# A change to a kernel

A Trainium2 kernel in raw Bass. Each change is traced through the code before it is run; then its result is given, and at the end why.

## The inputs

From the reference program:

~~~python
D_MODEL = 1024
BATCH = 1
SEQ = 256
DEPTH = 1
CHUNK = 64
D_MIX = D_MODEL
ATTN_HEADS = 8
ATTN_KV_HEADS = 2
HEAD_DIM = 64
ATTN_GROUP = ATTN_HEADS // ATTN_KV_HEADS
WINDOW = 128
WIN_CHUNKS = WINDOW // CHUNK
BAND = (WIN_CHUNKS + 1) * CHUNK
D_ATTN = ATTN_HEADS * HEAD_DIM
D_KV = ATTN_KV_HEADS * HEAD_DIM
POOL_WINDOWS = (2, 4, 8, 16)
POOL_GROUPS = len(POOL_WINDOWS)
D_POOL = D_MIX - D_ATTN
POOL_GROUP_DIM = D_POOL // POOL_GROUPS
D_IN = D_ATTN + 2 * D_KV + D_POOL
REL_BUCKETS = 32
REL_MAX_DIST = 128
PEER_KEYS = 128
PEER_EXPERTS = PEER_KEYS * PEER_KEYS
PEER_HEADS = 8
PEER_TOPK = 16
PEER_QDIM = 256
PEER_HALF = PEER_QDIM // 2
PEER_TOKEN_BLOCK = 128
EPS = 1e-6
NEG_INF = -1e30
N_HEADS = 8
HEAD_DIM_2 = D_MODEL // N_HEADS
ATTN_WIDTH = N_HEADS * HEAD_DIM_2
ROT_DIM = HEAD_DIM_2 // 4
ROPE_THETA = 500000.0
MOBA_BLOCK = 256
MOBA_TOPK = 3
Q_CHUNK = 32
LRU_WIDTH = D_MODEL
LRU_BLOCKS = 4
LRU_BLOCK_WIDTH = LRU_WIDTH // LRU_BLOCKS
CONV_WIDTH = 4
LRU_C = 8.0
def setup_inputs(seed=0):
    out = dict(first_inputs(seed))
    for name, value in second_inputs(seed + 1).items():
        if name != "x":
            out[name + "_2"] = value
    return out
def setup_inputs(seed=0):
    import zlib
    import numpy as np
    out = dict(_drawn_inputs(seed))
    spreads = {}
    factors = {'norm1_g': 3.441,
     'q_norm_g': 8.0,
     'k_norm_g': 8.0,
     'attn_sinks': 8.0,
     'pool_scale': 11.863,
     'norm2_g': 56.696,
     'b_rg_a_2': 64.0,
     'b_rg_i_2': 64.0,
     'rel_bias': 3.382,
     'attn_pre_norm_2': 6.232,
     'attn_post_norm_2': 32.027,
     'conv_b_2': 43.223,
     'mlp_pre_norm_2': 28.8,
     'mlp_post_norm_2': 33.855}
    for name, (base, spread) in spreads.items():
        noise = np.random.default_rng([zlib.crc32(name.encode()), seed]).standard_normal(out[name].shape)
        drawn = base * np.exp(spread * noise) if base else spread * noise
        out[name] = jnp.asarray(drawn.astype(out[name].dtype))
    for name, factor in factors.items():
        out[name] = (out[name] * factor).astype(out[name].dtype)
    return out
~~~

## The kernel

This version passes the check below. Parts that the changes do not touch are left out, as marked.

~~~python
import itertools
import math
from contextlib import ExitStack
import numpy as np
import concourse.bass as bass
from concourse import mybir
F32 = mybir.dt.float32
F32R = mybir.dt.float32r
U32 = mybir.dt.uint32
ALU = mybir.AluOpType
ACT = mybir.ActivationFunctionType
AX = mybir.AxisListType.X
P = 128
SEQ = 256
NT = SEQ // P
D = 1024
NC_ = D // P
EPS = 1e-6
NEG = -1e30
FLT_LOW = -3.0e38
HEADS = 8
KV = 2
HD = 64
QK_COLS = (HEADS + KV) * HD
CHUNK = 64
REL_LO = -(P + P - 1)
REL_N = 384
POOL_WINDOWS = (2, 4, 8, 16)
PH = 8
TOPK = 16
NKEYS = 128
SLOTS = NT * TOPK
TOPK_STAGES = 16
ROT = 32
HD2 = 128
RING = 4
SPLIT = 4
AHEAD = 3
QUERIES_FIRST = 2
LAST = 6
SLOTS_PER_QUERY = 8
LATE_FROM = 20
RESIDUAL_AT = 99
FIRST_QUERY_SLOTS = (12, 16)
GRING = 8
APART = 2
FIRST_LO_DVE = 2
SOFTPLUS = 26
W_Q, W_KV, W_P, W_OUT, W_PQ = 0, 4, 6, 10, 18
W_X2, W_QK2, W_G2, W_V2, W_GATES = 34, 42, 58, 66, 74
SPLIT_LATE = W_PQ + QUERIES_FIRST + 2
PRIOR = {13: 5, 14: 6, 15: 7, 16: 4, 17: 9, 18: 8, 19: 9, 20: 12, 21: 13, 22: 14, 23: 15, 24: 16}
OWN_HOME = (8, 9, 10, 11, 12, 114, 115)
W_BA, W_BL, W_OUT2, W_MLP, W_END = 90, 98, 106, 114, 178
HELD = range(W_X2 - 4, W_X2)
F_P, F_PQ, F_X2, F_QK2, F_RG, F_G2, F_GATES = 0, 2, 18, 26, 42, 58, 66
F_BA, F_BL, F_UP = 82, 90, 98
C_N1, C_PS, C_AP, C_CW, C_CB, C_BA, C_BI, C_LAM, C_MP, C_QG, C_N2, C_END = 0, 8, 12, 20, 52, 60, 68, 76, 84, 92, 94, 102
def turn_of(n):
    return n if n < HELD[0] else n - len(HELD)
def bc(ap, axis, n):
    a = ap.unsqueeze(axis)
    shape = list(a.shape)
    shape[axis] = n
    return a.broadcast_to(shape)
def topk_at(h, t):
    return (2 * h + t if h < 2 else h + 2) * TOPK_STAGES
def gates_at(h, t):
    return 2 * h + t + 1 if h < 2 else h + 3
def xn_at(k, t, half=1):
    return 1 + 2 * t + half if k == 1 else 5 if t == 0 else 6 + half
PAIR_BANKS = {(1, 0): (0, 1, 4, 5), (2, 1): (2, 3, 6, 7), (3, 1): (4, 5, 6, 7)}
def group_of(k, t):
    return 2 if (k, t) in PAIR_BANKS else 4
def turned_at(k, t, c):
    return 8 * k + 4 * t + c // 2 + 1
def operand_at(k, t, c):
    return turned_at(k, t, c)
def p_at(b, t, hh=0):
    return 4 + t if b else 1 if t == 0 else 2 + hh
HALVES = [slice(0, 512), slice(512, 1024)]
PARTS = [(2, 1), (3, 0), (3, 1), (4, 0), (4, 1)]
def part_at(r, t):
    return 2 * PARTS.index((r, t))
def norm_at(r, t):
    return 2 * r + t
def build(nc, A, out):
    ctx = ExitStack()
    with ctx:
# ... lines 90 to 93 left out
        ps = ctx.enter_context(nc.psum_tensor("ps", [P, 8, 512], F32))
        def banks(b, n=1):
            return ps[:, b:b + n, :].rearrange("p b n -> p (b n)")
        ring = sb("ring", [P, RING, 1024])
        held = sb("held", [P, len(HELD), 1024])
        x = sb("x", [P, NT, D])
        xn = sb("xn", [P, NT, D])
# ... lines 101 to 103 left out
        with nc.sbuf_tensor("arena", [P, 16384], F32) as arena:
# ... lines 105 to 108 left out
        with nc.sbuf_tensor("arena2", [P, 6144], F32) as arena2:
# ... lines 110 to 115 left out
        row_gain = sb("row_gain", [P, D])
# ... lines 117 to 130 left out
        rinv = sb("rinv", [P, NT])
# ... lines 132 to 137 left out
        def view(buf, at, *dims):
            n = math.prod(dims)
            names = " ".join(f"d{i}" for i in range(len(dims)))
            return buf[:, at:at + n].rearrange(
                f"p ({names}) -> p {names}", **{f"d{i}": v for i, v in enumerate(dims)})
        qk_ss, qk_root = acts[:, 0:20], acts[:, 20:40]
        qk_inv = view(acts, 40, 2, 10)
        qk_eps = acts[:, 60:62]
        new_ssq, new_mean = acts[:, 60:62], acts[:, 62:64]
        mx, negm, den, sinkm = (view(gel, 16 * i, NT, HEADS) for i in range(4))
        qn = view(arena, 0, NT, 5, P)
        qk_sq = view(arena, 1280, NT, QK_COLS)
        q_pool = view(arena, 2048, NT, 4, P)
        rel_tab = view(arena, 2560, REL_N)
        pp = view(arena, 3072, 4, SEQ)
        band = view(arena, 4096, 4, SEQ + P)
        pool_w = view(arena, 5632, 4, P)
        qT = view(arena, 6144, NT, 4, P)
        kT = view(arena, 7168, SEQ)
        v1 = view(arena, 7424, NT, KV, 2, HD)
        qpT = view(prob, 2048, 2, 2, SEQ)
        uv_ring = view(arena, 0, GRING, 2 * D)
        uv_at = (2, 1, 0, 3, 4, 5, 6, 7)
        q_rows = [view(arena, 3072, SEQ), view(prob, 2560, SEQ)]
        q0T = [view(arena, 3328, 2, P), qpT[:, 0, :, P:SEQ]]
        onehot = view(arena, 12288, REL_N)[0:32]
        projT = view(arena, 0, 48, SEQ)
        rg_w = view(arena, 12288, 4, 1024)
        v2 = xn
        sc_all = view(arena2, 0, PH, 4 * NKEYS)
        subk = view(arena2, 4096, 2 * PH, NKEYS)
        xc = view(arena2, 0, 8, SEQ)
        Rg = view(arena2, 2048, 8, SEQ)
        Ig = view(arena2, 4096, 8, SEQ)
        rope_cos = bias[0:ROT, 0, :]
        rope_sin = bias[0:ROT, 1, :]
        swapped = [projT[0:ROT, 16:24, :], prob[0:ROT, 0:2048].rearrange("p (h s) -> p h s", h=8)]
        a_buf = projT[:, 16:24, :]
        a_sq = view(arena, 12288, 8, SEQ)
        hid = projT[:, 0:8, :]
        def prob_group(b, g):
            if b == 0 and g < 4:
                return arena[:, 512 * g:512 * g + 512]
            if b == 0:
                return prob[:, 512 * g - 2048:512 * g - 1536]
            if g < 4:
                return arena[:, 2048 + 512 * g:2560 + 512 * g]
            return bias[:, 2 * g - 8:2 * g - 6, :].rearrange("p a b -> p (a b)")
        bias_flat = bias[:].rearrange("p h k -> p (h k)")
        sc_head0 = bias_flat[:, 0:512]
        scw2 = view(bias_flat, 512, 4, NKEYS)
        cand = view(bias_flat, 1024, NT, 256)
        cand2 = view(bias_flat, 1536, NT, 256)
        diag = view(prob, 0, GRING, P)
        eq = view(prob, 1024, 4, TOPK, TOPK)
        vals = sb("vals", [P, NT, 2, TOPK])
        ixu = sb("ixu", [P, 4, TOPK], U32)
        ixf = sb("ixf", [P, 4, TOPK])
        best = sb("best", [P, NT, TOPK])
        posu = sb("posu", [P, NT, TOPK], U32)
        poshl = sb("poshl", [P, NT, 2, TOPK], U32)
        posf = sb("posf", [P, NT, 2, TOPK])
        dec = sb("dec", [P, NT, 2, TOPK])
        idx_all = sb("idx_all", [P, PH, SLOTS], U32)
        nbest = sb("nbest", [P, NT])
        ex = sb("ex", [P, 2, NT, TOPK])
        exs = sb("exs", [P, 2, NT])
        exr = sb("exr", [P, 2, NT])
        gates = sb("gates", [P, 2, SLOTS])
        wts = sb("wts", [P, 2 * SLOTS])
        rel_dram = nc.dram_tensor("rel_scratch", (HEADS, REL_N), F32).ap()
        x_ld = [sem(f"x_ld{t}") for t in range(NT)]
        x_half, qk_eps_done = sem("x_half"), sem("qk_eps_done")
        cols_ld, sinks_ld, pool_ld, row_ld, cst_ld, subk_ld = map(
            sem, ("cols_ld", "sinks_ld", "pool_ld", "row_ld", "cst_ld", "subk_ld"))
        rel_st, bias_ld, out_st = map(sem, ("rel_st", "bias_ld", "out_st"))
        w_ready = [sem(f"w_ready{i}") for i in range(RING)]
        held_ld = [sem(f"held_ld{i}") for i in range(len(HELD))]
        w_used, w_hi, w_lo, rgw_ld = map(sem, ("w_used", "w_hi", "w_lo", "rgw_ld"))
# ... lines 217 to 219 left out
        sq_done, root_done, inv_done = map(sem, ("sq_done", "root_done", "inv_done"))
        new_mean_step = sem("new_mean_step")
        part_sq, gained_done, first_half_done = map(sem, ("part_sq", "gained_done", "first_half_done"))
# ... lines 223 to 253 left out
        gt_step, merged_done, sums_done = sem("gt_step"), sem("merged_done"), sem("sums_done")
# ... lines 255 to 262 left out
        def small(k, t):
            at = 448 + 16 * k + 8 * t
            return banks(7)[:, at:at + HEADS]
# ... lines 266 to 268 left out
        def split_pair(n):
            if n in (W_P + 2, W_P + 3):
                return pq_hl[:, n - W_P - 2]
            if n in (W_PQ, W_PQ + 1):
                return pq_hl[:, n - W_PQ]
            if n in (W_OUT, W_OUT + 1):
                return late_hl[:, n - W_OUT]
            if n in (W_OUT + 2, W_PQ + 2) or n >= W_MLP and (n - W_MLP) % 16 == 0:
# ... lines 277 to 282 left out
        def raw(n):
            at = held[:, n - HELD[0], :] if n in HELD else ring[:, turn_of(n) % RING, :]
            return at.rearrange("p (c n) -> p c n", n=P)
# ... lines 286 to 291 left out
        def turn_cols(n, count):
            at = n % (2 * SLOTS)
            return slice(at, at + count)
# ... lines 295 to 302 left out
        def _(sp_):
            sp_.dma_start(x[:, 0, 0:512], A["x"][:, 0, 0:512]).then_inc(x_half, 16)
            sp_.dma_start(x[:, 0, 512:D], A["x"][:, 0, 512:D]).then_inc(x_ld[0], 16)
# ... lines 306 to 313 left out
            for n in range(RING, HELD[0]):
# ... lines 315 to 318 left out
                if n == W_PQ + 5:
# ... lines 320 to 324 left out
                if n == 12:
                    sp_.dma_start(row_gain[:], A["norm2_g"].broadcast_to([P, D])).then_inc(row_ld, 16)
# ... lines 327 to 329 left out
            with sp_.Fori(0, (W_END - W_X2) // RING) as j:
                for s in range(RING):
                    n = W_X2 + s
                    sp_.wait_ge(w_lo, j * RING + (n - RING + 1))
                    at = turn_of(n) % RING
                    sp_.dma_start(ring[:, at, :], A["weights"][j * RING + n]).then_inc(w_ready[at], 16)
        @block.gpsimd
        def _(pool):
# ... lines 338 to 356 left out
            for n in range(FIRST_LO_DVE, W_PQ + QUERIES_FIRST):
                split_lo(n)
            def gather(h, c):
# ... lines 360 to 362 left out
                if n >= PH * SLOTS - APART:
                    pool.indirect_dma_start(uv_slot(n)[:, 0:D], None, A["peer_u"],
# ... lines 365 to 370 left out
            for h in range(PH):
                for c in range(SLOTS):
# ... lines 373 to 384 left out
                    if h == 0 and c == 4:
                        pool.wait_ge(w_used, W_OUT + 2)
                    if h == 0 and c == 6:
                        pool.wait_ge(w_used, W_OUT + 8)
                    gather(h, c)
            for k in range(APART):
                c = SLOTS - APART + k
                pool.indirect_dma_start(uv_slot(PH * SLOTS - APART + k)[:, D:2 * D], None, A["peer_v"],
# ... lines 393 to 407 left out
            with pool.Fori(0, (W_END - W_MLP) // 16) as i:
# ... lines 409 to 411 left out
        def _(act):
# ... lines 413 to 415 left out
            def square_sum(t, src):
                act.activation(xn[:, t, :], src, ACT.Square, accum_out=ssq[:, t:t + 1]).then_inc(sq_done, 1)
# ... lines 418 to 425 left out
            def square_root(r, t):
                act.wait_ge(sq_done, norm_at(r, t) + 1)
# ... lines 428 to 431 left out
                if (r, t) in PARTS:
                    act.wait_ge(part_sq, part_at(r, t) + 2)
                    eps = part_eps[:, t:t + 1]
                act.activation(root[:, t:t + 1], ssq[:, t:t + 1], ACT.Sqrt, bias=eps,
                               scale=1.0 / D).then_inc(root_done, 1)
            def first_half_square(r, t, src):
                act.activation(xn[:, t, 0:512], src, ACT.Square, accum_out=part_ssq[:, t:t + 1]).then_inc(part_sq, 1)
                act.wait_ge(part_sq, part_at(r, t) + 1)
                act.activation(part_eps[:, t:t + 1], part_ssq[:, t:t + 1], ACT.Identity,
                               bias=mlp_eps[:, t:t + 1] if r == 4 else eps_col[:],
                               scale=1.0 / D).then_inc(part_sq, 1)
            def second_half_square(t, src):
                act.activation(xn[:, t, 512:D], src, ACT.Square, accum_out=ssq[:, t:t + 1]).then_inc(sq_done, 1)
            def split_hi(n, i=None, step=8):
                def at(value, scale):
# ... lines 447 to 449 left out
                else:
                    act.wait_ge(w_ready[turn_of(n) % RING], at(16 * (turn_of(n) // RING + 1), step // RING * 16))
                if n >= SPLIT and n not in OWN_HOME:
                    act.wait_ge(w_used, at(PRIOR.get(n, n - SPLIT) + 1, step))
# ... lines 454 to 480 left out
            act.wait_ge(root_done, norm_at(0, 1) + 1)
# ... lines 482 to 489 left out
            act.wait_ge(w_used, W_KV + 2)
# ... lines 491 to 493 left out
            for t in range(NT):
                act.wait_ge(inv_done, norm_at(0, t) + 1)
                for half in range(2):
                    i = act.activation(v1[:, t, :, half, :], banks(6 + t)[:, P:2 * P].rearrange("p (k d) -> p k d", d=HD),
                                       ACT.Identity, scale=rinv[:, t:t + 1])
# ... lines 499 to 507 left out
            def pool_features(g):
                act.wait_ge(w_used, W_P + g + 1)
# ... lines 510 to 552 left out
            def pool_rows_out(t):
                act.wait_ge(pool_mm, t + 1)
                act.activation(q_pool[:, t].rearrange("p a b -> p (a b)"), banks(7 if t else 1), ACT.Identity,
                               scale=rinv[:, t:t + 1]).then_inc(q_pool_done, 1)
# ... lines 557 to 570 left out
            for n in range(W_OUT + 6, W_PQ + QUERIES_FIRST):
# ... lines 572 to 574 left out
            def mix_first_square(t):
# ... lines 576 to 579 left out
                act.activation(half_eps[:, t:t + 1], half_ssq[:, t:t + 1], ACT.Identity, bias=eps_col[:],
                               scale=1.0 / D).then_inc(half_sq, 1)
            def mix_second_square(t):
                act.wait_ge(mix_added, 2 * t + 2)
                act.activation(xn[:, t, 512:D], x[:, t, 512:D], ACT.Square,
                               accum_out=ssq[:, t:t + 1]).then_inc(sq_done, 1)
# ... lines 586 to 590 left out
            def query(m):
                act.wait_ge(w_used, W_PQ + m + 1)
                act.activation(qpT[:, m // 2 % 2, m % 2, :], banks((F_PQ + m) % 2)[:, 0:SEQ],
                               ACT.Identity).then_inc(proj_evac, 1)
            def first_queries(t):
                if t == 0:
                    act.wait_ge(q0_mm, 1)
                else:
                    act.wait_ge(w_used, W_PQ + 2)
# ... lines 600 to 610 left out
            def gate_exps(h, tiles=range(NT)):
                act.wait_ge(tk, topk_at(h, tiles[0]) + 9)
                act.wait_ge(inv_done, norm_at(1, tiles[-1]) + 1)
                if h >= 2:
                    act.wait_ge(gates_done, gates_at(h - 2, 1))
                for t in tiles:
                    act.activation(ex[:, h % 2, t, :], best[:, t, :], ACT.Exp, bias=nbest[:, t:t + 1],
                                   scale=rinv[:, t:t + 1], accum_out=exs[:, h % 2, t:t + 1]).then_inc(ex_done, 1)
            def x2_square(t):
                if t == 0:
                    act.wait_ge(v_used, PH * SLOTS - TOPK)
                    act.activation(xn[:, 0, :], banks(2, 2), ACT.Square, accum_out=ssq[:, 0:1]).then_inc(sq_done, 1)
# ... lines 623 to 666 left out
            for n in range(W_PQ + QUERIES_FIRST, SPLIT_LATE):
# ... lines 668 to 680 left out
            for h in range(PH):
                for p in range(SLOTS // 2):
# ... lines 683 to 687 left out
                    if h == 0 and p == 7:
                        query(QUERIES_FIRST)
                        split_hi(SPLIT_LATE + 2)
                    if h == 0 and p == 9:
                        query(QUERIES_FIRST + 1)
# ... lines 693 to 699 left out
                    m = QUERIES_FIRST + 2 + late
                    if late >= 0 and step == 0 and m < 2 * PH - AHEAD:
                        split_hi(W_PQ + m + AHEAD)
# ... lines 703 to 724 left out
            for m in range(8):
                split_hi(W_X2 + m + AHEAD)
                act.wait_ge(w_used, W_X2 + m + 1)
# ... lines 728 to 738 left out
            for m in range(16):
# ... lines 740 to 742 left out
                if m == 4:
                    act.dma_start(row_gain[:], A["attn_post"].broadcast_to([P, D])).then_inc(row_ld, 16)
# ... lines 745 to 748 left out
                act.wait_ge(w_used, W_QK2 + m + 1)
# ... lines 750 to 782 left out
            act.wait_ge(w_used, W_V2 + 8)
            act.copy(v2[:, 0, :], banks(4, 2)).then_inc(v2_act, 1)
            def gate_evacs(ms):
                for m in ms:
                    split_hi(W_GATES + m + AHEAD)
                    act.wait_ge(w_used, W_GATES + m + 1)
# ... lines 789 to 803 left out
            act.wait_ge(w_used, W_GATES + 16)
# ... lines 805 to 810 left out
            def first_sums(n, t):
                act.wait_ge(sums_done, 3 + 3 * n + 2 * t + 1)
                first_half_square(3 + n, t, banks(4 + 2 * t))
            def second_sums(n, t, last):
                if t == 0:
                    act.wait_ge(sums_done, 3 + 3 * n + 2)
                else:
                    act.wait_ge(w_used, last)
                second_half_square(t, banks(5 + 2 * t))
                square_root(3 + n, t)
            def scaled_eps(t):
# ... lines 822 to 824 left out
                act.activation(new_mean[:, t:t + 1], new_ssq[:, t:t + 1], ACT.Identity, bias=eps_col[:],
                               scale=1.0 / D).then_inc(new_mean_step, 1)
# ... lines 827 to 831 left out
            second_sums(0, 0, W_OUT2 + 8)
            first_sums(0, 1)
            evac_xT(3, 0, C_MP)
            second_sums(0, 1, W_OUT2 + 8)
            split_hi(W_MLP + 2)
            evac_xT(3, 1, C_MP)
            act.dma_start(row_gain[:], A["mlp_post"].broadcast_to([P, D])).then_inc(row_ld, 16)
            def mlp_turn(i):
                for m in range(16):
                    if not isinstance(i, int):
                        split_hi(W_MLP + m + AHEAD, i, 16)
                    elif W_MLP + 16 * i + m + AHEAD < W_END:
                        split_hi(W_MLP + 16 * i + m + AHEAD)
                    if m < 8:
                        act.wait_ge(w_used, i * 16 + (W_MLP + m + 1))
# ... lines 847 to 856 left out
            for t in range(NT):
                first_sums(1, t)
                second_sums(1, t, W_END)
            for t in range(NT):
                for half in range(2):
                    act.wait_ge(post_step, 4 + 2 * t + half + 1)
                    act.dma_start(out[t][:, HALVES[half]], x[:, t, HALVES[half]]).then_inc(out_st, 16)
            act.wait_ge(out_st, 16 * NT * 2)
        @block.vector
        def _(dve):
            def rstd(r, t):
                dve.wait_ge(root_done, norm_at(r, t) + 1)
                dve.reciprocal(rinv[:, t:t + 1], root[:, t:t + 1]).then_inc(inv_done, 1)
                dve.wait_ge(inv_done, norm_at(r, t) + 1)
            def normalised(t, src=None, with_gain=False):
                if with_gain:
                    for half in range(2):
                        at = slice(half * 512, (half + 1) * 512)
                        dve.scalar_tensor_tensor(out=xn[:, t, at], in0=x[:, t, at], scalar=rinv[:, t:t + 1],
                                                 in1=row_gain[:, at], op0=ALU.mult, op1=ALU.mult).then_inc(xn_done, 1)
                else:
                    dve.tensor_scalar(xn[:, t, :], x[:, t, :] if src is None else src, rinv[:, t:t + 1], None,
                                      ALU.mult).then_inc(xn_done, 1)
            def normalised_halves(t, src):
                for at in HALVES:
                    dve.tensor_scalar(xn[:, t, at], src[:, at], rinv[:, t:t + 1], None, ALU.mult).then_inc(xn_done, 1)
# ... lines 883 to 901 left out
            def weight_lo(n):
                if n:
                    dve.wait_ge(w_lo, n)
                dve.wait_ge(w_hi, n + 1)
                pair = split_pair(n)
                dve.tensor_tensor(pair[:, 1], raw(n), pair[:, 0].bitcast(F32), ALU.subtract).then_inc(w_lo, 1)
            evac_xT(0, 0, C_N1, range(0, 4))
            weight_lo(0)
            evac_xT(0, 0, C_N1, range(4, NC_))
            evac_xT(0, 1, C_N1, range(0, 4))
            weight_lo(1)
# ... lines 913 to 915 left out
            for t in range(NT):
                rstd(0, t)
# ... lines 918 to 1012 left out
            def pooled_lo(t):
                dve.wait_ge(pool_evac, 4 * t + 4)
                for g in range(4):
                    at = slice(t * P, (t + 1) * P)
                    dve.scalar_tensor_tensor(out=yT[:, 1, 4 + g, at], in0=banks(1 if t else 6)[:, g * P:(g + 1) * P],
                                             scalar=cols[:, C_PS + g:C_PS + g + 1], in1=yT[:, 0, 4 + g, at].bitcast(F32),
                                             op0=ALU.mult, op1=ALU.subtract).then_inc(pool_lo, 1)
            def heads_lo(t, kv):
# ... lines 1021 to 1023 left out
                for r in range(2):
                    rows = slice(r * HD, (r + 1) * HD)
                    at = (slice(2 * kv, 2 * kv + 2), slice(t * P, (t + 1) * P))
                    i = dve.tensor_tensor(yT[(rows, 1) + at], src[rows, :, r, :],
                                          yT[(rows, 0) + at].bitcast(F32), ALU.subtract)
                i.then_inc(aT_lo, 1)
            def mix_add(t, half):
                if t == 1 and half == 1:
                    dve.wait_ge(w_used, W_OUT + 8)
                else:
                    dve.wait_ge(sums_done, 2 * t + half + 1)
                at = slice(half * 512, (half + 1) * 512)
                dve.tensor_tensor(x[:, t, at], x[:, t, at], banks(4 + 2 * t + half), ALU.add).then_inc(mix_added, 1)
# ... lines 1037 to 1054 left out
            rstd(1, 0)
            normalised(0, with_gain=True)
# ... lines 1057 to 1077 left out
            def topk_stage(h, stage, tiles=(0, 1), ks=slice(0, TOPK)):
# ... lines 1079 to 1113 left out
                elif stage == 7:
# ... lines 1115 to 1117 left out
                    dve.wait_ge(inv_done, norm_at(1, tiles[-1]) + 1)
                    i = dve.scalar_tensor_tensor(out=nbest[:, ts], in0=best[:, ts, 0], scalar=-1.0, in1=rinv[:, ts],
# ... lines 1120 to 1149 left out
                step(3, dve.max_index(posu[:, t, top], best[:, t, top], small))
                dve.tensor_scalar(poshl[:, t, 0, top], posu[:, t, top], 3, None, ALU.logical_shift_right)
                step(4, dve.tensor_scalar(poshl[:, t, 1, top], posu[:, t, top], half - 1, None, ALU.bitwise_and))
                step(5, dve.tensor_copy(posf[:, t, :, top], poshl[:, t, :, top]))
                if h == 0 and t == 0:
                    dve.wait_ge(pT_done, 6)
                step(6, dve.tensor_tensor(eq[:, pair, top, 0:half], bc(posf[:, t, :, top], 3, half),
                                          bc(bc(iota16[:, top], 1, half), 1, 2), ALU.is_equal))
                step(7, dve.tensor_tensor(eq[:, pair, top, 0:half], eq[:, pair, top, 0:half],
                                          bc(ixf[:, pair, top], 2, half), ALU.mult))
                step(8, dve.tensor_reduce(dec[:, t, :, top], eq[:, pair, top, 0:half], AX, ALU.add))
                step(9, decode(h, 5, (t,), slice(1, half) if h == 0 and t == 0 else top))
            def next_eight(h, t, steps):
                for k in steps:
                    if k < 4:
                        topk_stage(h, k + 2, (t,))
                    elif k == 4:
                        dve.wait_ge(tk, topk_at(h, t) + 6)
                        dve.wait_ge(inv_done, norm_at(1, t) + 1)
                        dve.scalar_tensor_tensor(out=nbest[:, t:t + 1], in0=best[:, t, 0:1], scalar=-1.0,
                                                 in1=rinv[:, t:t + 1], op0=ALU.mult, op1=ALU.mult).then_inc(tk, 1)
                        dve.match_replace(cand2[:, t, :], best[:, t, 0:half], cand[:, t, :], FLT_LOW).then_inc(tk, 1)
                    else:
                        topk_stage(h, k + 3, (t,), slice(half, TOPK))
            def make_gates(h, tiles=(0, 1)):
                ts = slice(tiles[0], tiles[-1] + 1)
                n = gates_at(h, tiles[-1])
                dve.wait_ge(ex_done, h * NT + tiles[-1] + 1)
                dve.reciprocal(exr[:, h % 2, ts], exs[:, h % 2, ts]).then_inc(gt_step, 1)
                dve.wait_ge(gt_step, n)
                if h >= 2:
                    dve.wait_ge(w_done, (h - 1) * SLOTS)
                dve.tensor_tensor(gates[:, h % 2, :].rearrange("p (t k) -> p t k", t=NT)[:, ts], ex[:, h % 2, ts],
                                  bc(exr[:, h % 2, ts], 2, TOPK), ALU.mult).then_inc(gates_done, 1)
            def topk_steps(h, p):
                if h == 0 and p == 4:
                    weight_lo(W_PQ + QUERIES_FIRST)
                    first_eight(0, 1)
                elif h == 0 and 5 <= p < 9:
                    next_eight(0, 1, NEXT_STEPS[p - 5])
                    if p == 6:
                        weight_lo(W_PQ + QUERIES_FIRST + 1)
                elif h == 0 and p == 11:
                    first_eight(1, 0)
                elif h == 0 and 12 <= p < 16:
                    next_eight(1, 0, NEXT_STEPS[p - 12])
                elif h == 1 and p == 0:
                    first_eight(1, 1)
                elif h == 1 and 1 <= p < 5:
                    next_eight(1, 1, NEXT_STEPS[p - 1])
                elif h == 1 and 5 <= p < 12:
                    for stage in range((0, 2, 4, 6, 8, 10, 13)[p - 5], (2, 4, 6, 8, 10, 13, 16)[p - 5]):
                        topk_stage(2, stage)
            def late_query(h, p):
                late, step = divmod(h * SLOTS + 2 * p - LATE_FROM + 2, SLOTS_PER_QUERY)
                if step == 0 and 0 <= late < W_X2 - SPLIT_LATE:
                    weight_lo(SPLIT_LATE + late)
            def expert_dot(h, c):
                n = h * SLOTS + c
                u = uv_slot(n)[:, 0:D]
                dve.wait_ge(uv_ready[n % GRING], 16 * (n // GRING + 1))
                dve.tensor_tensor_reduce(u, u, xn[:, c // TOPK, :], 1.0, 0.0, ALU.mult, ALU.add,
                                         acts[:, turn_cols(n, 1)]).then_inc(dots_done, 1)
                if 1 < h < PH - 1 and c < TOPK_STAGES:
                    topk_stage(h + 1, c)
                if h == 4 and 0 <= c - TOPK < SOFTPLUS // 2:
                    softplus(2 * (c - TOPK))
                    softplus(2 * (c - TOPK) + 1)
            def expert_pair(h, p):
                c = 2 * p
                last = h * SLOTS + c - (PH * SLOTS - LAST)
                if last < 0:
                    expert_dot(h, c)
                    expert_dot(h, c + 1)
                    topk_steps(h, p)
                    late_query(h, p)
                else:
                    expert_dot(h, c)
                    last_diagonal(h, c, last)
                    expert_dot(h, c + 1)
                    last_diagonal(h, c + 1, last + 1)
            def last_diagonal(h, c, last):
                n = h * SLOTS + c
                dve.wait_ge(gel_done, (PH * SLOTS - LAST) // 2 + last + 1)
                dve.wait_ge(v_used, n - GRING + 1)
                dve.tensor_scalar(diag[:, n % GRING, :], ident[:], gates[:, h % 2, c:c + 1], gel[:, turn_cols(n, 1)],
                                  ALU.mult, ALU.mult).then_inc(last_diag, 1)
            def keep_sums(t):
                dve.tensor_copy(x[:, t, :], banks(2 + 2 * t, 2)).then_inc(x2_done, 1)
            first_eight(0, 0)
            next_eight(0, 0, range(0, 2))
            pooled_lo(1)
            for kv in range(KV):
                heads_lo(1, kv)
            next_eight(0, 0, range(2, 13))
            dve.wait_ge(xn_done, xn_at(1, 0))
            expert_dot(0, 0)
            expert_dot(0, 1)
            make_gates(0, (0,))
            mix_add(1, 0)
            expert_dot(0, 2)
            mix_add(1, 1)
            expert_dot(0, 3)
            evac_xT(1, 1, C_N2)
            expert_dot(0, 4)
            expert_dot(0, 5)
            for h in range(PH):
                for p in range(SLOTS // 2):
                    if h == 0 and p < 3:
                        continue
                    expert_pair(h, p)
                    if h == 0 and p == 5:
                        rstd(1, 1)
                        normalised(1, with_gain=True)
                    if h == 0 and p == 7:
                        make_gates(0, (1,))
                    if h == 0 and p == 15:
                        make_gates(1, (0,))
                    if h == 1 and p == 6:
                        make_gates(1, (1,))
                    if h == PH - 1 and p == 11:
                        rstd(2, 0)
                        normalised(0, banks(2, 2))
                        keep_sums(0)
                    if h == PH - 1 and p == 15:
                        evac_xT(2, 0, C_AP)
                if 0 < h < PH - 1:
                    make_gates(h + 1)
            rstd(2, 1)
            normalised_halves(1, banks(4, 2))
            evac_xT(2, 1, C_AP)
            weight_lo(W_X2 + 1)
            keep_sums(1)
            for m in range(8):
                for back in (1, 2, 3):
                    if back == 1:
                        dve.wait_ge(proj_evac, F_X2 + m + 1)
                    else:
                        dve.wait_ge(conv_step, 3 * m + back - 1)
                    dve.scalar_tensor_tensor(out=xc[:, m, back:], in0=banks((F_X2 + m) % 2)[:, 0:SEQ - back],
                                             scalar=cols[:, C_CW + 8 * (3 - back) + m:C_CW + 8 * (3 - back) + m + 1],
                                             in1=xc[:, m, back:], op0=ALU.mult, op1=ALU.add).then_inc(conv_step, 1)
            dve.wait_ge(cst_ld, 64)
            for n in range(2):
                rows = projT[0:ROT, 8 * n:8 * n + 8, :]
                dve.wait_ge(swap_ld[n], 32)
                dve.tensor_tensor(swapped[n], swapped[n], bc(rope_sin, 1, 8), ALU.mult).then_inc(rope_step, 1)
                dve.tensor_tensor(rows, rows, bc(rope_cos, 1, 8), ALU.mult).then_inc(rope_step, 1)
                dve.wait_ge(rope_step, 2 * n + 2)
                dve.tensor_tensor(rows, rows, swapped[n], ALU.add).then_inc(rope_done, 1)
            dve.wait_ge(rope_done, 2)
            def g_out(m):
                dve.wait_ge(w_used, W_G2 + m + 1)
# ... lines 1303 to 1316 left out
            dve.wait_ge(w_used, W_V2 + 8)
# ... lines 1318 to 1320 left out
            dve.wait_ge(lru_step, 1)
            dve.wait_ge(th_done, 8)
            dve.scalar_tensor_tensor(out=Rg.rearrange("p a b -> p (a b)"), in0=a_sq.rearrange("p a b -> p (a b)"), scalar=1.0,
                                     in1=Rg.rearrange("p a b -> p (a b)"), op0=ALU.add, op1=ALU.mult).then_inc(lru_step, 1)
            dve.tensor_tensor(Ig[:], Ig[:], xc[:], ALU.mult).then_inc(lru_step, 1)
            dve.wait_ge(lru_step, 3)
            dve.wait_ge(sqrt_done, 1)
            dve.tensor_tensor(Ig[:], Ig[:], Rg[:], ALU.mult).then_inc(lru_step, 1)
            dve.wait_ge(lru_step, 4)
            for c in range(8):
                dve.tensor_tensor_scan(xc[:, c, :], a_buf[:, c, :], Ig[:, c, :], 0.0, ALU.mult,
                                       ALU.add).then_inc(lru_step, 1)
            dve.wait_ge(lru_step, 12)
            dve.wait_ge(proj_evac, F_G2 + 8)
            dve.tensor_tensor(xc[:], xc[:], projT[:, 24:32, :], ALU.mult).then_inc(hl_done, 1)
            for n, b in enumerate((2, 3, 6, 7)):
                dve.wait_ge(aT_done, 4 + n + 1)
                c = slice(2 * n, 2 * n + 2)
                split_lo(yT, c, banks(b).rearrange("p (a b) -> p a b", a=2)).then_inc(aT_lo, 1)
            for m in range(8):
                dve.wait_ge(w_used, W_BA + m + 1)
                dve.tensor_tensor(projT[:, 32 + m, :], banks((F_BA + m) % 2)[:, 0:SEQ], projT[:, 32 + m, :],
                                  ALU.mult).then_inc(gated_evac, 1)
                dve.wait_ge(hl_hi, m + 1)
                split_lo(xT, m, xc[:, m, :]).then_inc(hl_lo, 1)
            for m in range(8):
                dve.wait_ge(w_used, W_BL + m + 1)
                both = banks((F_BL + m) % 2)[:, 0:SEQ]
                dve.tensor_tensor(both, both, projT[:, 40 + m, :], ALU.mult).then_inc(gated_evac, 1)
                dve.wait_ge(gated_evac, 8 + m + 1)
                dve.tensor_tensor(both, both, projT[:, 32 + m, :], ALU.add).then_inc(merged_done, 1)
                dve.wait_ge(merged_done, 3 * m + 1)
                dve.tensor_copy(yT[:, 0, m, :], both).then_inc(merged_done, 1)
                dve.wait_ge(merged_done, 3 * m + 2)
                split_lo(yT, m, both).then_inc(merged_done, 1)
            def gained(r, n, t, half):
                if half == 0:
                    dve.wait_ge(part_sq, part_at(r, t) + 1)
                else:
                    dve.wait_ge(sq_done, norm_at(r, t) + 1)
                sums = banks(4 + 2 * t + half)
                dve.tensor_tensor(sums, sums, row_gain[:, HALVES[half]], ALU.mult).then_inc(gained_done, 1)
            def new_x(r, n, t):
                rstd(r, t)
                dve.wait_ge(gained_done, 4 * n + 2 * t + 2)
                for half, at in enumerate(HALVES):
                    dve.scalar_tensor_tensor(out=x[:, t, at], in0=banks(4 + 2 * t + half), scalar=rinv[:, t:t + 1],
                                             in1=x[:, t, at], op0=ALU.mult, op1=ALU.add).then_inc(post_step, 1)
            dve.wait_ge(row_ld, 32)
            for half in range(2):
                gained(3, 0, 0, half)
            new_x(3, 0, 0)
            gained(3, 0, 1, 0)
            evac_xT(3, 0, C_MP)
            gained(3, 0, 1, 1)
            new_x(3, 0, 1)
            evac_xT(3, 1, C_MP)
            with dve.Fori(0, 4) as i:
                for m in range(9):
                    if m < 8:
                        dve.wait_ge(hid_main, i * 8 + (m + 1))
                        dve.tensor_tensor(hid[:, m, :], up_rest(m), hid[:, m, :], ALU.add).then_inc(hid_sum, 1)
                        dve.wait_ge(hid_sum, i * 8 + (m + 1))
                        dve.scalar_tensor_tensor(out=up_main(m), in0=hid[:, m, :], scalar=0.0, in1=hid[:, m, :],
                                                 op0=ALU.max, op1=ALU.mult).then_inc(hid_sq, 1)
                    if m >= 1:
                        dve.wait_ge(hid_hi, i * 8 + m)
                        split_lo(yT, m - 1, up_main(m - 1)).then_inc(hid_done, 1)
            dve.wait_ge(row_ld, 48)
            for t in range(NT):
                for half in range(2):
                    gained(4, 1, t, half)
                new_x(4, 1, t)
        @block.tensor
        def _(pe):
            def transposes(k, t, chunks=range(NC_)):
                for c in chunks:
                    if c % 4 == 0 and k == 1:
                        pe.wait_ge(mix_added, 2 * t + c // 4 + 1)
                    elif c % 4 == 0 and k == 3:
                        pe.wait_ge(post_step, 2 * t + c // 4 + 1)
                    elif c % 4 == 0 and k == 0:
                        pe.wait_ge(x_half if t == 0 and c == 0 else x_ld[t], 16)
                    elif c % 4 == 0:
                        pe.wait_ge(xn_done, xn_at(k, t, c // 4))
                    src = xn if k == 2 else x
                    i = pe.transpose(turned_chunk(k, t, c), src[:, t, c * P:(c + 1) * P], ident[:])
                    if c % 2 == 1:
                        i.then_inc(tr_done, 1)
            def weight(n, turn=None):
                pe.wait_ge(w_lo, n + 1 if turn is None else turn * 8 + (n + 1))
                return split_pair(n)
            def matmul3(dst, lhs, rhs, start, stop):
                pe.matmul(dst, lhs[0], rhs[0], start=start, stop=False)
                pe.matmul(dst, lhs[0], rhs[1], start=False, stop=False)
                return pe.matmul(dst, lhs[1], rhs[0], start=False, stop=stop)
            def parts(pair, *where):
                return [pair[(slice(None), k) + where] for k in range(2)]
            def product(f, n, rhs, wait, turn=None, chunks=range(NC_)):
                w = weight(n, turn)
                wait()
                for c in chunks:
                    i = matmul3(banks(f % 2)[:, 0:SEQ], parts(w, c), rhs(c),
                                c == 0, c == NC_ - 1)
                if c == NC_ - 1:
                    i.then_inc(w_used, 1)
            def up_product(m, n):
# ... lines 1428 to 1432 left out
                i.then_inc(w_used, 1)
            def up_tile(m, n, t, chunks):
                w = weight(n)
                at = slice(t * P, (t + 1) * P)
                for c in chunks:
                    if c % 2 == 0 or c == chunks[0]:
                        pe.wait_ge(xT_dve, operand_at(3, t, c))
                    for part in range(2):
                        i = pe.matmul(banks(m).rearrange("p (a n) -> p a n", a=2)[:, :, at], w[:, part, c, :],
                                      xT[:, :, c, at], start=c == 0 and part == 0, stop=c == NC_ - 1 and part == 1)
                if c == NC_ - 1 and t == 1:
                    i.then_inc(w_used, 1)
# ... lines 1445 to 1454 left out
            def row_half(w, lhs, t, half, first, last):
                return matmul3(banks(4 + 2 * t + half).rearrange("p (c n) -> p c n", n=P), lhs,
                               parts(w, slice(4 * half, 4 * half + 4)), first, last)
            def row_product(n, lhs, first, last):
                w = weight(n)
                for t in range(NT):
                    for half in range(2):
                        i = row_half(w, lhs(t), t, half, first, last)
                i.then_inc(w_used, 1)
            def half_rows(w_at, lhs, t, last, first=False):
                w = weight(w_at)
                for half in range(2):
                    i = row_half(w, lhs, t, half, first, last)
                return i
            def row_products_by_tile(weights, lhs, ready, turn_tile0=lambda: None):
                for n, (w_at, chunk) in enumerate(weights):
                    ready(chunk)
                    w = weight(w_at)
                    for half in range(2):
                        i = row_half(w, lhs(chunk, 0), 0, half, False, n == len(weights) - 1)
                        if n == len(weights) - 1:
                            i.then_inc(sums_done, 1)
                for half in range(2):
                    for n, (w_at, chunk) in enumerate(weights):
# ... lines 1479 to 1481 left out
                        if half == 1:
                            i.then_inc(w_used, 1)
                    if half == 0:
                        i.then_inc(sums_done, 1)
# ... lines 1486 to 1494 left out
            for n in range(4):
# ... lines 1496 to 1503 left out
                i.then_inc(w_used, 1)
# ... lines 1505 to 1509 left out
            for n in range(2):
# ... lines 1511 to 1517 left out
                i.then_inc(w_used, 1)
            def pool_features(g, chunks=range(NC_)):
                product(F_P + g, W_P + g, xTc, evacuated(F_P + g) if g >= 2 else (lambda: None), chunks=chunks)
            def pool_rows(n, t):
                pe.wait_ge(pool_lo, 4 * t + n + 1)
                i = half_rows(W_OUT + n, parts(yT, 4 + n, slice(t * P, (t + 1) * P)), t, False, n == 0)
                if t == 1:
                    i.then_inc(w_used, 1)
# ... lines 1526 to 1601 left out
            def head_rows(t):
                for half in range(2):
                    for c in range(4):
# ... lines 1605 to 1607 left out
                        if t == 1 and half == 1:
                            i.then_inc(w_used, 1)
                    if t == 0 or half == 0:
                        i.then_inc(sums_done, 1)
# ... lines 1612 to 1615 left out
            def first_queries(t):
                for c in range(NC_):
                    w = weight(W_PQ + c // 4)
# ... lines 1619 to 1623 left out
                    if t == 1 and c % 4 == 3:
                        i.then_inc(w_used, 1)
# ... lines 1626 to 1658 left out
            def query_product(m):
                product(F_PQ + m, W_PQ + m, xTc, evacuated(F_PQ + m))
# ... lines 1661 to 1672 left out
            def expert(n):
# ... lines 1674 to 1681 left out
                for half in range(2):
                    j = pe.matmul(banks(2 + 2 * t + half), diag[:, n % GRING, :],
                                  uv_slot(n)[:, D + half * 512:D + (half + 1) * 512],
# ... lines 1685 to 1699 left out
            for n in range(6, PH * SLOTS):
# ... lines 1701 to 1703 left out
                if n in FIRST_QUERY_SLOTS:
                    query_product(QUERIES_FIRST + FIRST_QUERY_SLOTS.index(n))
                if n == 18:
                    for m in range(QUERIES_FIRST, QUERIES_FIRST + 2):
                        key_scores(m)
                late, step = divmod(n - LATE_FROM, SLOTS_PER_QUERY)
                m = QUERIES_FIRST + 2 + late
# ... lines 1711 to 1729 left out
            i.then_inc(w_used, 1)
# ... lines 1731 to 1739 left out
            for kind in range(2):
                for m in range(8):
# ... lines 1742 to 1745 left out
                    for ic in range(2):
                        at = (g % 2 * 4 + ic * 2 + jc) * P
                        i = pe.matmul(banks(f % 2)[:, 0:SEQ], w[:, at:at + P], xc[:, 2 * g + ic, :],
# ... lines 1749 to 1777 left out
            for n, b in enumerate((2, 3, 6, 7)):
                for h in (2 * n, 2 * n + 1):
                    for t in range(NT):
                        at = h % 2 * SEQ + t * P
                        for kt in range(t + 1):
                            g = GROUPS.index((t, kt, h // 4))
                            i = pe.matmul(banks(b)[:, at:at + P], v2[:, kt, h * P:(h + 1) * P],
# ... lines 1785 to 1798 left out
            for c in range(4):
                pe.wait_ge(merged_done, 3 * c + 3)
                row_product(W_OUT2 + c, lambda t: parts(yT, c, slice(t * P, (t + 1) * P)), c == 0, False)
            def merged(c):
                pe.wait_ge(merged_done, 3 * c + 3)
            row_products_by_tile([(W_OUT2 + c, c) for c in range(4, 8)], rows_of_yT, merged,
# ... lines 1805 to 1816 left out
            for i in range(4):
# ... lines 1818 to 1822 left out
                for m in range(8 if i < 3 else 4):
# ... lines 1824 to 1829 left out
                    j.then_inc(w_used, 1)
            def hidden(m):
                pe.wait_ge(hid_done, 8 * 3 + m + 1)
            row_products_by_tile([(W_END - 8 + m, m) for m in range(4, 8)], rows_of_yT, hidden)
# ... lines 1834 to 1842 left out
def kernel(**inputs):
# ... lines 1844 to 1851 left out
    down = g["w_mlp_down_2"][0].reshape(32, P, D)
    mlp = [t for i in range(4) for t in (up[8 * i:8 * i + 8], down[8 * i:8 * i + 8])]
    stream = [
# ... lines 1855 to 1857 left out
        g["w_out"][0].reshape(8, P, D)[[4, 5, 6, 7, 0, 1, 2, 3]],
# ... lines 1859 to 1863 left out
        w2[:, 2048:3072].reshape(8, P, D),
# ... lines 1865 to 1867 left out
        g["w_out_2"][0].reshape(8, P, D),
# ... lines 1869 to 1880 left out
    at, to = np.arange(SEQ)[:, None], np.arange(SEQ)[None]
    band = np.stack([((at <= to) & (to - at < w)) / np.minimum(to + 1, w) - (at == to) for w in POOL_WINDOWS], axis=1)
    band = np.concatenate([band[:P], band[P:, :, P:]], axis=2)
    arrays = {
        "x": g["x"][0].reshape(NT, P, D).transpose(1, 0, 2),
# ... lines 1886 to 1903 left out
    assert arrays["weights"].shape[0] == W_END
# ... lines 1905 to 1911 left out
    out = nc.dram_tensor("out_x", (NT, P, D), F32, kind="ExternalOutput").ap()
    build(nc, aps, out)
    r = _run(nc, [feed], core_ids=[0])
    return r.results[0]["out_x"].reshape(1, SEQ, D)
~~~

## The check

Each version is built for the chip and then run in the instruction-level simulator with its race detector on. The run must end, and the outputs must be finite and agree with the reference within bounds. A version can fail by a data race, a semaphore race, a deadlock, NaN or inf, wrong values, a read of memory that it has not written, or a refusal by the build. The simulator fills memory that was never written with NaN and refuses most reads of bytes that still belong to an earlier tile.

## Change 1, to the kernel above

~~~diff
--- before.py
+++ after.py
@@ -175,6 +175,7 @@
         a_buf = projT[:, 16:24, :]
         a_sq = view(arena, 12288, 8, SEQ)
         hid = projT[:, 0:8, :]
+        gained_sums = view(arena, 2048, NT, D)
         def prob_group(b, g):
             if b == 0 and g < 4:
                 return arena[:, 512 * g:512 * g + 512]
@@ -1353,26 +1354,26 @@
                 dve.tensor_copy(yT[:, 0, m, :], both).then_inc(merged_done, 1)
                 dve.wait_ge(merged_done, 3 * m + 2)
                 split_lo(yT, m, both).then_inc(merged_done, 1)
-            def gained(r, n, t, half):
-                if half == 0:
-                    dve.wait_ge(part_sq, part_at(r, t) + 1)
+            def gained(n, t, half, last):
+                if t == 1 and half == 1:
+                    dve.wait_ge(w_used, last)
                 else:
-                    dve.wait_ge(sq_done, norm_at(r, t) + 1)
-                sums = banks(4 + 2 * t + half)
-                dve.tensor_tensor(sums, sums, row_gain[:, HALVES[half]], ALU.mult).then_inc(gained_done, 1)
+                    dve.wait_ge(sums_done, 3 + 3 * n + 2 * t + half + 1)
+                dve.tensor_tensor(gained_sums[:, t, HALVES[half]], banks(4 + 2 * t + half),
+                                  row_gain[:, HALVES[half]], ALU.mult).then_inc(gained_done, 1)
             def new_x(r, n, t):
                 rstd(r, t)
                 dve.wait_ge(gained_done, 4 * n + 2 * t + 2)
                 for half, at in enumerate(HALVES):
-                    dve.scalar_tensor_tensor(out=x[:, t, at], in0=banks(4 + 2 * t + half), scalar=rinv[:, t:t + 1],
+                    dve.scalar_tensor_tensor(out=x[:, t, at], in0=gained_sums[:, t, at], scalar=rinv[:, t:t + 1],
                                              in1=x[:, t, at], op0=ALU.mult, op1=ALU.add).then_inc(post_step, 1)
             dve.wait_ge(row_ld, 32)
             for half in range(2):
-                gained(3, 0, 0, half)
+                gained(0, 0, half, W_OUT2 + 8)
             new_x(3, 0, 0)
-            gained(3, 0, 1, 0)
+            gained(0, 1, 0, W_OUT2 + 8)
             evac_xT(3, 0, C_MP)
-            gained(3, 0, 1, 1)
+            gained(0, 1, 1, W_OUT2 + 8)
             new_x(3, 0, 1)
             evac_xT(3, 1, C_MP)
             with dve.Fori(0, 4) as i:
@@ -1389,7 +1390,7 @@
             dve.wait_ge(row_ld, 48)
             for t in range(NT):
                 for half in range(2):
-                    gained(4, 1, t, half)
+                    gained(1, t, half, W_END)
                 new_x(4, 1, t)
         @block.tensor
         def _(pe):
~~~

### Trace

1. The diff by hunk.
- `gained_sums = view(arena, 2048, NT, D)`: a new name over arena words 2048 to 4095.
- `gained`: loses its waits on `part_sq` and `sq_done`, waits on `sums_done` or `w_used` instead, and writes SBUF rather than its own PSUM bank.
- `new_x`: `in0` moves from `banks(4 + 2 * t + half)` to `gained_sums[:, t, at]`.
- Calls: four for the first block with `W_OUT2 + 8`, and those of the final loop with `W_END`.

2. Does the view fit, and whose bytes are these? It spans 2·1024 = 2048 words, ending at 4096 of 16384. `projT` holds 256 words per chunk, so these are chunks 8 to 15. `hid = projT[:, 0:8, :]` ends at word 2048 and does not overlap. `prob_group(1, g)` for g < 4 is `arena[:, 2048 + 512 * g:2560 + 512 * g]`, exactly this region. Probabilities of the second attention therefore lived here.

3. Can PE still be reading those probabilities at the first `gained`? The PE loop over `(2, 3, 6, 7)` multiplies `v2` by them. Later PE products increment `w_used` through W_BA, W_BL and W_OUT2. The first `gained` follows DVE waits such as `dve.wait_ge(w_used, W_BL + m + 1)` with m = 7. The Trainium skill's TensorE page states that matmuls start and complete in program order, so the attention reads are over. Chunks 16 to 47 lie at word 4096 and above. Closed.

4. Are the new counts right? `head_rows` increments `sums_done` for three of four halves, giving 3. `row_products_by_tile` adds two for tile 0 and one for tile 1 half 0.
- n=0: t0h0 waits 3+0+0+0+1 = 4, t0h1 waits 5, t1h0 waits 6, and t1h1 waits `w_used` 114 = W_OUT2 + 8.
- n=1: t0h0 waits 7, t0h1 waits 8, t1h0 waits 9, and t1h1 waits 178 = W_END.

`second_sums` uses 3+3n+2 for t0 and `last` for t1, which agrees. No wait is early and none is unreachable.

5. Does `new_x` read complete data? `dve.wait_ge(gained_done, 4 * n + 2 * t + 2)` gives 2, 4, 6, 8. Calls are h0, h1 for tile 0, then h0, h1 for tile 1, so every count includes both halves of its tile. `rstd` still waits for `root_done`. The SBUF read after write on DVE has a semaphore, which the VectorE page requires. Operands are `[128, 512]` fp32 with one PSUM input at most, so they are legal.

6. Can old `gained_sums` be overwritten before `new_x(3, …)` reads it? The second use starts after DVE's whole MLP loop. Its sums depend on the k=3 transposes, which wait for `post_step` up to 4, so the first reads are complete. Closed.

7. Does PE overwrite banks 4 to 7 too soon? `transposes(3, t)` waits `post_step` at 2t + c//4 + 1. The relevant `post_step` comes from `new_x`, which waited for `gained_done` and `root_done`. For t=1, both of its PSUM reads end before `post_step` 3. The ACT squares end before the root. Closed.

8. Is `row_gain` replaced while still read? The ACT load of `mlp_post` follows `evac_xT(3, 1, C_MP)`, whose transposes depend on `post_step` 3 and 4. All four first-block `gained` calls precede those. The second block waits `row_ld` 48. Closed.

9. What did the removed waits order? The old half-0 wait was `part_sq >= part_at(r, t) + 1`, met when ACT finished `first_half_square`. The old half-1 wait was `sq_done`, met when ACT finished `second_half_square`. They protected an in-place PSUM write, but also kept ACT and DVE out of the same bank.

10. Run tile 0 of n=0 by hand. ACT's `first_sums(0, 0)` waits `sums_done >= 4`, then squares `banks(4)` into `xn`. DVE's `gained(0, 0, 0, …)` waits `sums_done >= 4` too, then multiplies `banks(4)`. The same increment frees both. For half 1, ACT waits 5 and reads `banks(5)`; DVE waits 5 and reads `banks(5)`. Neither waits for the other. All 128 partitions are read, so bank and quadrant coincide.

11. Does another DVE wait separate them? Before the first `gained` DVE waits `row_ld` 32, but that load was issued by ACT long before, in the QK2 loop at m == 4. It says nothing about the squares. `new_x` waits for the root only after both `gained` calls.

12. Does the last block repeat this? At n=1, `first_sums(1, 0)` and `gained(1, 0, 0, W_END)` both wait `sums_done >= 7` and read bank 4. For t=1 half 1 both wait `w_used >= 178` and read bank 7. DVE's `row_ld` 48 again comes from a load issued before the MLP.

13. Are two reads harmless here? No bytes change, so values alone would not race. The PSUM page, however, says that a ScalarE read beside a VectorE read in one bank and quadrant raises `PSUM_COLLISION`, and that colliding readers mostly get wrong data. The check counts a PSUM bank conflict among data races. Whether its detector counts a pair of reads is not shown in the printed lines; that is the remaining doubt.

14. Weighing: counts, aliasing, operand legality and PE reuse all close, with the probability region as the riskiest new SBUF write and the `w_used` wait closing it. What stays open is step 10: four banks, twice each, are read by ACT and DVE with nothing ordering the pair. A PSUM bank conflict is the forecast, reported at the first half of tile 0; a detector that ignores read pairs would let the version pass.

Verdict before the run: it fails with a data race (chance of passing: 40 in 100).

### Result

The version failed with a data race.

~~~text
PsumBankConflict: PSUM bank conflict (core 0): Activation READ(ps) and the earlier DVE READ(ps) both use PSUM bank 4, partitions 0-31, and nothing orders them: the earlier instruction is DVE instruction #1195 and engine Activation is only synchronized with DVE instructions through #1194.
Prior Instruction I-5764 : DVE TensorTensor wait:S[sums_done]>=4 out=[dt.float32@arena_set+2048:[[16384, 128], [1, 512]]] in=[dt.float32@ps_set+2048:[[4096, 128], [1, 512]], dt.float32@row_gain_set:[[1024, 128], [1, 512]]] op=AluOpType.mult  update:S[gained_done]++1
Current Instruction I-3778 : ACT Activation wait:S[sums_done]>=4 out=[dt.float32@xn_set:[[2048, 128], [1, 512]], dt.float32@part_ssq_set:[[2, 128], [1, 1]]] in=[dt.float32@ps_set+2048:[[4096, 128], [1, 512]], 0, 1, 0] func=ActivationFunctionType.Square  update:S[part_sq]++1
~~~

## Why change 1 failed

Another version passed the same check. Against the failing version (the hunks that bear on the fault; 3 others are left out):

~~~diff
--- before.py
+++ after.py
@@ -175,7 +175,6 @@
         a_buf = projT[:, 16:24, :]
         a_sq = view(arena, 12288, 8, SEQ)
         hid = projT[:, 0:8, :]
-        gained_sums = view(arena, 2048, NT, D)
         def prob_group(b, g):
             if b == 0 and g < 4:
                 return arena[:, 512 * g:512 * g + 512]
@@ -1354,26 +1351,26 @@
                 dve.tensor_copy(yT[:, 0, m, :], both).then_inc(merged_done, 1)
                 dve.wait_ge(merged_done, 3 * m + 2)
                 split_lo(yT, m, both).then_inc(merged_done, 1)
-            def gained(n, t, half, last):
-                if t == 1 and half == 1:
-                    dve.wait_ge(w_used, last)
+            def gained(r, n, t, half):
+                if half == 0:
+                    dve.wait_ge(part_sq, part_at(r, t) + 1)
                 else:
-                    dve.wait_ge(sums_done, 3 + 3 * n + 2 * t + half + 1)
-                dve.tensor_tensor(gained_sums[:, t, HALVES[half]], banks(4 + 2 * t + half),
-                                  row_gain[:, HALVES[half]], ALU.mult).then_inc(gained_done, 1)
+                    dve.wait_ge(sq_done, norm_at(r, t) + 1)
+                sums = banks(4 + 2 * t + half)
+                dve.tensor_tensor(sums, sums, row_gain[:, HALVES[half]], ALU.mult).then_inc(gained_done, 1)
             def new_x(r, n, t):
                 rstd(r, t)
                 dve.wait_ge(gained_done, 4 * n + 2 * t + 2)
                 for half, at in enumerate(HALVES):
-                    dve.scalar_tensor_tensor(out=x[:, t, at], in0=gained_sums[:, t, at], scalar=rinv[:, t:t + 1],
+                    dve.scalar_tensor_tensor(out=x[:, t, at], in0=banks(4 + 2 * t + half), scalar=rinv[:, t:t + 1],
                                              in1=x[:, t, at], op0=ALU.mult, op1=ALU.add).then_inc(post_step, 1)
             dve.wait_ge(row_ld, 32)
             for half in range(2):
-                gained(0, 0, half, W_OUT2 + 8)
+                gained(3, 0, 0, half)
             new_x(3, 0, 0)
-            gained(0, 1, 0, W_OUT2 + 8)
+            gained(3, 0, 1, 0)
             evac_xT(3, 0, C_MP)
-            gained(0, 1, 1, W_OUT2 + 8)
+            gained(3, 0, 1, 1)
             new_x(3, 0, 1)
             evac_xT(3, 1, C_MP)
             with dve.Fori(0, 4) as i:
@@ -1390,7 +1387,7 @@
             dve.wait_ge(row_ld, 48)
             for t in range(NT):
                 for half in range(2):
-                    gained(1, t, half, W_END)
+                    gained(4, 1, t, half)
                 new_x(4, 1, t)
         @block.tensor
         def _(pe):
~~~

The rule comes from the message and the Trainium skill's PSUM page: ScalarE and VectorE may not be in one bank and 32-partition quadrant at once, and a pair of reads counts.

The failing `gained` waits `sums_done >= 3 + 3 * n + 2 * t + half + 1`. For `gained(0, 0, 0, W_OUT2 + 8)` that is 3+0+0+0+1 = 4. ACT's `first_sums(0, 0)` waits `sums_done, 3 + 3 * n + 2 * t + 1`, also 4. One PE increment therefore releases DVE's multiply (I-5764) and ACT's Square (I-3778), both reading `banks(4)`. Neither waits for the other: ACT is synchronized with DVE only through #1194, and the multiply is #1195.

The repair restores `dve.wait_ge(part_sq, part_at(r, t) + 1)`. `part_at(3, 0)` is 2, so the wait is 3, the increment carried by that very Square. Half 1 waits `sq_done` at `norm_at(3, 0) + 1` = 7, carried by `second_half_square`. DVE now enters each bank after ACT's read has completed. Writing the product back into PSUM is safe behind the same waits. This cures the conflict.

A run on the chip could go wrong too: the PSUM page measured ScalarE-read with VectorE-read raising `PSUM_COLLISION` on trn2, with colliding readers mostly getting wrong data. The failing version on a chip: not run.

The trace in hindsight. The forecast was right. Steps 9 and 10 decided it: the removed waits had kept DVE out of the bank until ACT's read was done, and the replacement gives both engines the value 4 on `sums_done` for `banks(4)`.

No step that the forecast rests on is false. Step 9 is loose in one place: `part_at(r, t) + 1` is met by the Square, before the Identity that ends `first_half_square`. The recounts agree: 4, 5 and 6 then `w_used` 114 for the first block, 7, 8 and 9 then 178 for the last, and the view ends at word 4096.

Step 13's doubt, whether the detector counts two reads, is settled: the message names READ against READ. Step 14's forecast of tile 0's first half matches bank 4. The later banks of steps 12 and 14 are not in the message. Step 4's count through `row_products_by_tile` has some left-out lines, but the printed increments carry it.

To carry over. When an in-place PSUM update becomes a read into SBUF and its wait on another engine's read is dropped, check whether ScalarE and VectorE are now released into the same bank and quadrant by the same semaphore value; two reads also collide.
